# A change to a kernel

A Trainium2 kernel in raw Bass. Each change is traced through the code before it is run; then its result is given, and at the end why.

## The inputs

From the reference program:

~~~python
D_MODEL = 1024
BATCH = 1
SEQ = 512
DEPTH = 1
CHUNK = 64
LEFT_CHUNKS = 8
BAND = (LEFT_CHUNKS + 1) * CHUNK
Q_BLOCK = 128
MLA_HEADS = 8
MLA_Q_RANK = 256
MLA_KV_RANK = 128
MLA_NOPE = 64
MLA_ROPE = 32
MLA_QK = MLA_NOPE + MLA_ROPE
MLA_V = 64
ROPE_THETA = 10000.0
CA_HEADS = 8
CA_HEAD_DIM = 64
REL_CLIP = 128
D_MIX = MLA_HEADS * MLA_V + CA_HEADS * CA_HEAD_DIM
D_IN = MLA_Q_RANK + MLA_KV_RANK + MLA_ROPE + 3 * CA_HEADS * CA_HEAD_DIM
D_FF = 2816
CONV_WIDTH = 3
N_MOD = 6
EPS = 1e-6
NEG_INF = -1e30
PLE_DIM = 256
HEAD_DIM = 64
D_MIX_2 = D_MODEL
SB_HEADS = D_MIX_2 // 2 // HEAD_DIM
RET_HEADS = D_MIX_2 // 2 // HEAD_DIM
SB_WIDTH = SB_HEADS * HEAD_DIM
RET_WIDTH = RET_HEADS * HEAD_DIM
D_IN_2 = 3 * SB_WIDTH + 4 * RET_WIDTH
RET_CHUNK = 128
ROPE_BASE = 10000.0
N_EXPERTS = 32
TOP_K = 4
D_EXPERT = D_MODEL
SWIGLU_LIMIT = 7.0
SWIGLU_ALPHA = 1.702
MOE_BLOCK = 128
_drawn_inputs = setup_inputs
def setup_inputs(seed=0):
    out = dict(first_inputs(seed))
    for name, value in second_inputs(seed + 1).items():
        if name != "x":
            out[name + "_2"] = value
    return out
def setup_inputs(seed=0):
    import zlib
    import numpy as np
    out = dict(_drawn_inputs(seed))
    spreads = {}
    factors = {'g_q_latent': 5.261,
     'g_mla_q': 4.086,
     'g_mla_k': 5.913,
     'g_ca_q': 3.649,
     'g_ca_k': 4.397,
     'sb_q_gain_2': 4.136,
     'sb_k_gain_2': 4.453,
     'ret_q_gain_2': 3.098,
     'ret_k_gain_2': 3.193,
     'ret_gn_gain_2': 3.277,
     'ret_gn_bias_2': 8.282,
     'b_up_gate_2': 7.199,
     'b_down_2': 8.0,
     'g_ple_norm_2': 200.0,
     'b_router_2': 3.619}
    for name, (base, spread) in spreads.items():
        noise = np.random.default_rng([zlib.crc32(name.encode()), seed]).standard_normal(out[name].shape)
        drawn = base * np.exp(spread * noise) if base else spread * noise
        out[name] = __import__('jax').numpy.asarray(drawn.astype(out[name].dtype))
    for name, factor in factors.items():
        out[name] = (out[name] * factor).astype(out[name].dtype)
    return out
~~~

## The kernel

This version passes the check below. Parts that the changes do not touch are left out, as marked.

~~~python
import numpy as np
import concourse.bass as bass
from concourse import mybir
FP = mybir.dt.float32
BF = mybir.dt.bfloat16
FR = mybir.dt.float32r
I32 = mybir.dt.int32
U32 = mybir.dt.uint32
ALU = mybir.AluOpType
ACT = mybir.ActivationFunctionType
AX = mybir.AxisListType.X
P = 128
S = 512
NT = S // P
D = 1024
KT = D // P
# ... lines 17 to 26 left out
NE = 32
MAXSLOT = 50
# ... lines 29 to 34 left out
SPLIT = list(range(HALVES))
# ... lines 36 to 66 left out
               ("tok_high", np.tile(2 * P * (np.arange(NT) // 2), (P, 1))),
               ("trash", TRASH + p[:, None]), ("no_trash", -(TRASH + p[:, None])), ("pmod", np.tile((p % 32)[:, None], (1, P)))]),
    ]
    where, cols, packs = {}, [], {}
    at = 0
# ... lines 72 to 78 left out
    return where, packs, np.concatenate(cols, axis=1).astype(np.float32)
def program(nc, g, out):
    where, packs, _ = constants()
    BASE = 16512
    KB = 1024
    names = [0]
    def at(off, shape, dt=FP, name=None):
        names[0] += 1
        return nc.alloc_sbuf_tensor_at(f"{name or 't'}_{names[0]}", shape, dt, offset=BASE + int(off))
# ... lines 88 to 95 left out
    def take_C(shape, dt=FP, name=None):
# ... lines 97 to 115 left out
    R = 112 * KB
# ... lines 117 to 138 left out
    bias = at(R + 40 * KB, [P, H, 2 * P], name="bias")
# ... lines 140 to 216 left out
    xeT = [at(R + 52 * KB, [P, KT, P], FR, name="xeT_hi"), at(R + 91 * KB + 512, [P, KT, P], FR, name="xeT_lo")]
# ... lines 218 to 221 left out
    pick = at(R + 80 * KB, [P, NT, P], BF, name="pick")
    found3 = at(R + 81 * KB, [P, NT, 3 + 3 * NE], BF, name="found3")
    last_hot = at(R + 80 * KB, [P, S], name="last_hot")
    bias3 = at(R + 82 * KB, [3 * NE, 2 * D], BF, name="bias3")
# ... lines 226 to 229 left out
    def cc(n):
        return conc[:, where[n][0]:where[n][0] + where[n][1]]
    T = [96 * KB]
    def take_T(shape, dt=FP, name=None):
        t = at(T[0], shape, dt, name)
        T[0] += -(-int(np.prod(shape[1:])) * (2 if dt == BF else 4) // 32) * 32
        return t
    logits = take_T([P, NT, NE], name="logits")
    top8 = take_T([P, NT, 8], name="top8")
# ... lines 239 to 245 stand in the diff
    nblk = take_T([P, 4, NE], name="nblk")
# ... lines 247 to 262 stand in the diff
    bank = [nc.alloc_psum_tensor(f"bank{i}", [P, 512], FP) for i in range(8)]
    xo = [at(R + (48 + 4 * i) * KB, [P, D], name=f"xo{i}") for i in range(2)]
    fgate = [at(R + (56 + 4 * i) * KB, [P, D], name=f"fgate{i}") for i in range(2)]
    hn_d = nc.dram_tensor("hn_rows", [S + P, D], FP).ap()
    acc_d = nc.dram_tensor("moe_sum", [S + P, D], FP).ap()
    pp_d = nc.dram_tensor("ple_rows", [S, D], FP).ap()
    ext_d = nc.dram_tensor("rel_bias_ext", [H, 3 * P], FP).ap()
    def cols(w, c0, n, k0=0, kn=None):
        kn = kn or w.shape[0] // P
# ... lines 272 to 318 left out
    FIRST = (0, 1, 2, 3, 0, 1, 2, 3, 0, 2, 1, 0, 1, 3, 1, 2, 3, 1, 2)
    assert len(FIRST) == UP0
    place = [FIRST[i] if i < UP0 else (i - UP0) % 3 if i < DOWN0 else (i - DOWN0 + 2) % 3 if i < IN20 else (i - IN20) % 2 if i < OUT20
             else (3, 0, 1)[i - OUT20] for i in range(ND)]
    before = [max((j for j in range(i) if place[j] == place[i]), default=None) for i in range(ND)]
# ... lines 324 to 356 left out
    def product(label, b=None):
        if b is None:
            b = rot[0] % 8
            rot[0] += 1
        order.append((label, b))
# ... lines 362 to 446 left out
        for t in range(NT):
            product(("wout2", n, t))
    for t in range(NT):
        product(("pT", t))
    for t in range(NT):
        for n in range(2):
            product(("ple", t, n))
        for j in range(2):
# ... lines 455 to 460 stand in the diff
            product(("bd", t, n), (4, 5, 0, 2, 1, 3, 4, 5)[2 * t + n])
    uses = [0] * 8
    told = [0] * 8
    bank_of = {}
    for label, b in order:
        assert label not in bank_of, label
        uses[b] += 1
        told[b] += label[0] != "O"
        bank_of[label] = (b, uses[b], told[b])
    FU, TK = list(told), list(uses)
# ... lines 471 to 484 left out
    sem = nc.alloc_semaphore
# ... lines 486 to 491 left out
    s_xhi = sem("expert_rows_hi")
# ... lines 493 to 495 left out
    bank_full = [sem(f"bank_full{i}") for i in range(8)]
    bank_taken = [sem(f"bank_taken{i}") for i in range(8)]
    s_lin, s_empty, s_row, s_gate = sem("linear_part"), sem("empty_places"), sem("row_numbers"), sem("gates_and_rows")
    late_full = [sem(f"late_full{i}") for i in range(8)]
    late_taken = [sem(f"late_taken{i}") for i in range(8)]
    s_mset, s_bias, s_taps, s_qs, s_top8, s_ge, s_ix = (sem(n) for n in (
        "constants_set", "bias_windows", "conv_taps", "stick_q_gain", "top_values", "gate_exp", "scatter_index"))
    s_con, s_vrow, s_c, s_pos, s_rows1, s_ext, s_biasr = (sem(n) for n in (
# ... lines 504 to 527 stand in the diff
    s_out = sem("final_rows")
    s_held = sem("held")
    s_stored = [sem(f"out_stored{i}") for i in range(2)]
    chain_v, chain_a, chain_g = sem("vector_chain"), sem("scalar_chain"), sem("gpsimd_chain")
    def rows_of(nz):
        return xn_mlp if nz == 1 else xn
    def norm_cols(nz, k):
# ... lines 535 to 548 left out
    def full(eng, label):
        b, n, m = bank_of[label]
        eng.wait_ge((late_full if label in late else bank_full)[b], m)
        return bank[b]
    def taken(eng, label):
        b, n, m = bank_of[label]
        eng.wait_ge((late_taken if label in late else bank_taken)[b], n)
    def take(ins, label):
        ins.then_inc((late_taken if label in late else bank_taken)[bank_of[label][0]], 1)
# ... lines 558 to 561 left out
    def blk3(ap, n=4):
        return ap.rearrange("p (a b) -> p a b", a=n)
    def bc(ap, axis, shape):
        return ap.unsqueeze(axis).broadcast_to(shape)
    def row_bcast(ap1d, n, parts=P):
        return bass.AP(tensor=ap1d.tensor, offset=ap1d.offset, ap=[[0, parts], [1, n]])
    def slot_reg(eng, row, s, hi):
        return eng.value_load(slot_i[0:1, row, slot_at(s)],
                              min_val=0, max_val=hi)
# ... lines 571 to 586 left out
    def half_done(eng, i, h):
        if h % 2 == 0:
            eng.wait_ge(half_read[h // 2], i + 1)
        elif h < 8:
            eng.wait_ge(bank_full[UP_ORDER[h // 2]], i + (FU[UP_ORDER[h // 2]] + 1))
        else:
            eng.wait_ge(bank_full[h // 2], i + FU[h // 2])
    def top_of(h):
        return SPLIT.index(h) % TOPS
    def top_before(i, h):
        n = SPLIT.index(h)
        if isinstance(i, int):
            left = [(j, k) for j in range(i + 1) for k in SPLIT if (k < 8 or j) and (j, k) < (i, h) and top_of(k) == top_of(h)]
            return left[-1] if left else None
        return (i, SPLIT[n - TOPS]) if n >= TOPS else (i - 1, SPLIT[max(m for m in range(len(SPLIT)) if m % TOPS == n)])
    def slot_at(i):
        return slice(i, i + 1) if isinstance(i, int) else bass.ds(i, 1)
    def n_slots(eng):
        return eng.value_load(nb_i[0:1, 0:1], min_val=NE, max_val=47)
    with nc.Block() as block:
        @block.sync
        def _(sp):
# ... lines 609 to 626 left out
            def used(i):
# ... lines 628 to 630 left out
                if chunks[i][0][0] == "ada" and chunks[i][0][1] in PARTS and chunks[i][0][1] != 3:
                    sp.wait_ge(s_part, PARTS.index(chunks[i][0][1]) + 1)
# ... lines 633 to 654 left out
            for n, c in enumerate((2, 5)):
                src = v["b_ada"][0, c * D:(c + 1) * D]
                sp.dma_start(gbias[:, n, :], row_bcast(src, D)).then_inc(s_gb, 16)
# ... lines 658 to 662 left out
            sp.dma_start(conb[:, :], v["consts"][:, packs["b"][0]:packs["b"][0] + packs["b"][1]]).then_inc(s_conb, 16)
# ... lines 664 to 666 left out
            sp.dma_start(gnrow[:, 0, :], row_bcast(v["ret_gn_gain_2"][0, :], CW)).then_inc(s_gn, 16)
            sp.dma_start(gnrow[:, 1, :], row_bcast(v["ret_gn_bias_2"][0, :], CW)).then_inc(s_gn, 16)
# ... lines 669 to 671 left out
            sp.dma_start(grow_f[:, :], row_bcast(v["g_ffn_norm_2"][0, :], D)).then_inc(s_grf, 16)
            sp.dma_start(wrt[:, :, :], w["w_router_2"].rearrange("(k p) n -> p k n", p=P)).then_inc(s_wrt, 16)
            sp.dma_start(brt[:, :], row_bcast(v["b_router_2"][0, :], NE)).then_inc(s_wrt, 16)
            sp.dma_start(ptok[:, :, :], v["p_2"][0, 0].rearrange("(t p) n -> p t n", p=P)).then_inc(s_ptok, 16)
            sp.dma_start(conc[:, :], v["consts"][:, packs["c"][0]:packs["c"][0] + packs["c"][1]]).then_inc(s_conc, 16)
            sp.dma_start(bsum[:, :], v["b_up_gate_2"][0]).then_inc(s_bsum, 16)
# ... lines 678 to 693 left out
            sp.wait_ge(s_acc, 16 * NT)
            sp.wait_ge(s_xn, 4 * NT)
# ... lines 696 to 698 left out
            sp.wait_ge(s_slots, 1)
            sp.wait_ge(s_acc, 32 * NT)
            nb = n_slots(sp)
# ... lines 702 to 723 left out
        def _(pool):
            link = Chain(pool, chain_g)
            v = g
            pool.dma_start(posi[:, 0, :].unsqueeze(2), v["positions"].rearrange("a (t p) -> p t a", p=P), allow_slow_non_contiguous=True).then_inc(s_pos, 16)
            pool.dma_start(posi[:, 1, :].unsqueeze(2), v["positions_2"].rearrange("a (t p) -> p t a", p=P), allow_slow_non_contiguous=True).then_inc(s_pos, 16)
# ... lines 729 to 787 left out
            nb = n_slots(pool)
# ... lines 789 to 802 left out
        def _(act_e):
# ... lines 804 to 843 left out
            def hT_hi(nz, t):
                taken(act_e, ("xT", nz, t, 1))
                taken(act_e, ("xT", nz, t, 0))
                dst = {0: hT_top[0], 1: hTs[0], 2: hT_top[2]}[nz]
                fn(dst[:, :, t * P:(t + 1) * P], hT[:, :, t * P:(t + 1) * P], ACT.Copy).then_inc(s_thi, 1)
            def top(label, *hs_):
                for h in hs_:
# ... lines 851 to 853 left out
                    src, _, dst, _, _ = half_cols(label, h)
# ... lines 855 to 901 left out
            def out_T(kind, t):
# ... lines 903 to 907 left out
                else:
                    dst = hT_top[1][:, 0:4, cols_t] if kind == 1 else out_top[kind - 2][:, :, cols_t]
                    fn(dst, blk3(b[:, :]), ACT.Copy).then_inc(s_ohi, 1)
            act_e.nop().then_inc(s_hi, BEHIND)
# ... lines 912 to 923 left out
            for j, (a, dst) in enumerate(zip(ang, (trig1, trig2))):
                act_e.wait_ge(s_ang, j + 1)
                fn(dst[:, :, :, :], a[:, :, :, :], ACT.Sin).then_inc(s_trig, 1)
# ... lines 927 to 982 left out
            def while_attending(s):
                if 8 <= s < 12:
                    cols_t = slice((s - 8) * P, (s - 7) * P)
                    fn(hT_top[1][:, 4:8, cols_t], hT[:, 4:8, cols_t], ACT.Copy).then_inc(s_ohi, 1)
# ... lines 987 to 992 left out
            def up_hi(c, gv):
                act_e.wait_ge(ring_in[arrives[("up", c)][0]], arrives[("up", c)][1])
# ... lines 995 to 1000 left out
                fn(u_hi[gv][:, :, :], up_half(c, gv), ACT.Copy).then_inc(s_uhi, 1)
            up_hi(0, 0)
            up_hi(0, 1)
            def act_hi(k):
# ... lines 1005 to 1007 left out
                fn(act_top[k][:, :], act[:, k, :], ACT.Copy).then_inc(s_ahi, 1)
            for i in range(FB + 1):
# ... lines 1010 to 1013 left out
                if i < FB:
                    for gv, dst in ((0, cgate), (1, cval)):
# ... lines 1016 to 1023 left out
                        fn(dst[i % 2][:, :], b[:, :], ACT.Identity, scale=vec[:, VEC2 + j:VEC2 + j + 1],
                           bias=vec[:, VCB + j:VCB + j + 1]).then_inc(s_conv, 1)
# ... lines 1026 to 1064 left out
            fn(rg[:, :, :], rg[:, :, :], ACT.Silu).then_inc(s_sg, 1)
# ... lines 1066 to 1074 left out
            def embedding(t):
                for u in range(NT) if t == 0 else ():
                    label = ("pT", u)
                    b = full(act_e, label)
                    take(fn(pT[:, :, u * P:(u + 1) * P], blk3(b[:, 0:2 * P], 2), ACT.Copy), label)
# ... lines 1080 to 1082 left out
            def tiles_T(dst, k6, k7):
                for j, (b, k) in enumerate(((6, k6), (7, k7))):
                    act_e.wait_ge(bank_full[b], k)
                    fn(dst[0][:, 4 * j:4 * j + 4, :], blk3(bank[b][:, :]), ACT.Copy).then_inc(s_xhi, 1)
            def split_hi(i, *hs_):
                for h in hs_:
                    src = half_in(act_e, i, h)
                    last = top_before(i, h)
                    if last is not None:
                        half_done(act_e, *last)
                    fn(w_hi[top_of(h)][:, :], src[:, :], ACT.Copy).then_inc(s_hi, 1)
            def glu_parts(i, j):
                act_e.wait_ge(bank_full[j], FU[j] + 1 + i)
# ... lines 1096 to 1110 stand in the diff
            act_e.wait_ge(s_pp, 16 * NT)
            split_hi(0, 4, 5)
            take(fn(gatesT[:, :], full(act_e, ("gT",))[0:NE, :], ACT.Copy), ("gT",))
# ... lines 1114 to 1145 stand in the diff
            def gate_top(j):
                if j % 2:
                    act_e.wait_ge(bank_full[4 + j // 2], nb + FU[4 + j // 2])
                else:
                    act_e.wait_ge(half_read[j // 2], nb + 1)
                src = half_in(act_e, nb, GATES_AT + j)
                fn(gate_hi[j][:, :], src[:, :], ACT.Copy).then_inc(s_top, 1)
            def square(t):
                act_e.wait_ge(s_xr, 4 * NT + t + 1)
                k = 4 * NT + t
                link(fn(junk[:, :], x[:, t, :], ACT.Square, accum_out=stat[:, k:k + 1]))
                fn(stat[:, 20 + k:21 + k], stat[:, k:k + 1], ACT.Sqrt, scale=1.0 / D, bias=eps[:, 0:1]).then_inc(s_sq, 1)
            def columns(t):
                label = ("xT", 4, t, 0)
                b = full(act_e, label)
                for k in range(4):
                    ins = fn(hT[:, k, t * P:(t + 1) * P], b[:, k * P:(k + 1) * P], ACT.Copy, scale=norm_cols(4, k)[0])
# ... lines 1163 to 1165 left out
                fn(hT_top[3][:, 0:4, cols_t], hT[:, 0:4, cols_t], ACT.Copy).then_inc(s_thi, 1)
                taken(act_e, ("xT", 4, t, 1))
                fn(hT_top[3][:, 4:8, cols_t], hT[:, 4:8, cols_t], ACT.Copy).then_inc(s_thi, 1)
# ... lines 1169 to 1194 left out
        def _(pe):
            mm = nc.tensor.matmul
            def acquire(label):
                b, n, m = bank_of[label]
                if n > 1:
                    pe.wait_ge((late_taken if label in late else bank_taken)[b], n - 1)
                return bank[b]
            def publish(ins, label):
                ins.then_inc((late_full if label in late else bank_full)[bank_of[label][0]], 1)
# ... lines 1204 to 1209 left out
            def norm(nz, between=None):
                for t in range(NT):
                    if between:
                        between(t)
                    pe.wait_ge(s_xn, nz * NT + t + 1)
# ... lines 1215 to 1298 left out
            pe.nop().then_inc(half_read[4], 1)
            pe.nop().then_inc(half_read[5], 1)
# ... lines 1301 to 1312 left out
            def part_T(c):
                pe.wait_ge(s_part, PARTS.index(c) + 1)
# ... lines 1315 to 1318 left out
            def part_rows(c):
                pe.wait_ge(s_part, PARTS.index(c) + 1)
# ... lines 1321 to 1436 left out
            pe.wait_ge(s_kd, 1)
            pe.wait_ge(s_rqd, NT)
            for n in range(NT):
# ... lines 1440 to 1448 left out
                if n:
                    pe.wait_ge(s_st, n)
# ... lines 1451 to 1473 left out
            def embedding(t):
                taken(pe, ("pT", t))
                for n in range(2):
                    b = acquire(("ple", t, n))
                    for k in range(2):
                        ins = mm(b[:, :], pT[:, k, t * P:(t + 1) * P], w_ple[:, k, n * CW:(n + 1) * CW], start=k == 0, stop=k == 1)
                    publish(ins, ("ple", t, n))
            pe.wait_ge(s_ptok, 16)
            for t in range(NT):
                b = acquire(("pT", t))
                for j in range(2):
                    ins = tr(b[:, j * P:(j + 1) * P], ptok[:, t, j * P:(j + 1) * P])
                publish(ins, ("pT", t))
            norm(3, embedding)
            pe.wait_ge(s_wrt, 32)
            b = acquire(("router",))
            for t in range(NT):
                hT_stands(3, t)
# ... lines 1492 to 1513 stand in the diff
            def find(i, k7):
                pe.wait_ge(bank_taken[7], k7)
                pe.wait_ge(s_pick, i + 1)
                for t in range(NT):
                    ins = mm(bank[7][:, 0:3 + 3 * NE], pick[:, t, :], found3[:, t, :], start=t == 0, stop=t == NT - 1)
                ins.then_inc(bank_full[7], 1)
            def turn(src, k6, k7):
                for b, k, j in ((6, k6, 0), (7, k7, 1)):
                    pe.wait_ge(bank_taken[b], k)
                    for m in range(4):
                        ins = tr(bank[b][:, m * P:(m + 1) * P], src[:, (4 * j + m) * P:(4 * j + m + 1) * P])
                    ins.then_inc(bank_full[b], 1)
            def fill(b, lhs, bcol, i, h0):
                hi, lo = lhs
                if bcol is not None:
                    mm(bank[b][:, :], hot[:, :], bias3[:, bcol:bcol + CW], start=True, stop=False)
                for h in (h0, h0 + 1):
                    pe.wait_ge(s_lo, split_no(i, h))
                    wh, wl = (a[:, :].rearrange("p (k n) -> p k n", k=KT // 2) for a in (w_hi[top_of(h)], w_lo[h]))
                    for k in range(KT // 2):
# ... lines 1534 to 1536 left out
                        ins = mm(bank[b][:, :], lo[:, kk, :], wh[:, k, :], start=False, stop=kk == KT - 1)
                    ins.then_inc(half_read[h // 2] if h == h0 else bank_full[b], 1)
            def up(i, j):
                if j == 0:
                    pe.wait_ge(bank_taken[6], TK[6] + 1 if isinstance(i, int) else 2 * i + TK[6])
                    pe.wait_ge(bank_taken[7], 3 * i + (TK[7] + 2))
                    pe.wait_ge(s_hotu, i + 1)
                c = UP_ORDER[j]
                pe.wait_ge(bank_taken[c], TK[c] + i)
                fill(c, xeT, c * CW, i, 2 * j)
            def down(i, at_, h0, k6, k7):
                pe.wait_ge(bank_taken[6], k6)
                pe.wait_ge(bank_taken[7], k7)
                for n in range(2):
                    pe.wait_ge(bank_taken[4 + n], TK[4 + n] + i)
                    fill(4 + n, eaT, None, at_, h0 + 2 * n)
            def turn_ea(i, k6, k7):
# ... lines 1554 to 1566 stand in the diff
            turn(rows, TK[6] + 1, TK[7] + 4)
            pe.wait_ge(s_slots, 1)
            nb = n_slots(pe)
            with pe.Fori(1, nb) as i:
                up(i, 0)
                turn_ea(i - 1, 2 * i + TK[6], 3 * i + (TK[7] + 2))
                up(i, 1)
                up(i, 2)
                find(i + 2, 3 * i + (TK[7] + 3))
                up(i, 3)
                pe.wait_ge(s_got, 16 * i + 32)
                turn(rows, 2 * i + (TK[6] + 1), 3 * i + (TK[7] + 4))
                down(i - 1, i, 8, 2 * i + (TK[6] + 1), 3 * i + (TK[7] + 3))
            turn_ea(nb - 1, 2 * nb + TK[6], 3 * nb + (TK[7] + 2))
            down(nb - 1, nb, 0, 2 * nb + (TK[6] + 1), 3 * nb + (TK[7] + 3))
# ... lines 1582 to 1587 left out
            def rows_T(t):
                pe.wait_ge(s_xn, 4 * NT + t + 1)
# ... lines 1590 to 1614 left out
        def _(dve):
            link = Chain(dve, chain_v)
            ve = nc.vector
            dve.nop().then_inc(s_lo, BEHIND)
            tt, ts, stt = ve.tensor_tensor, ve.tensor_scalar, ve.scalar_tensor_tensor
            def norm(nz, columns=None, then=None):
# ... lines 1621 to 1631 left out
                for t in range(NT):
                    k = nz * NT + t
                    dve.wait_ge(s_sq, k + 1)
# ... lines 1635 to 1639 left out
                    if nz == 3:
                        link(ts(xn[t % 2][:, :], x[:, t, :], stat[:, 40 + k:41 + k], None, ALU.mult))
                        tt(xn[t % 2][:, :], xn[t % 2][:, :], grow_f[:, :], ALU.mult).then_inc(s_xn, 1)
                    else:
                        ts(rows_of(nz)[t % 2][:, :], x[:, t, :], stat[:, 40 + k:41 + k], None, ALU.mult).then_inc(s_xn, 1)
# ... lines 1645 to 1656 left out
            def hT_lo(nz, t):
# ... lines 1658 to 1660 left out
                tt(lo[:, :, cols_t], hT[:, :, cols_t], hi[:, :, cols_t].bitcast(FP), ALU.subtract).then_inc(s_tlo, 1)
            def low(label, *hs_):
                for h in hs_:
                    dve.wait_ge(s_top, half_no[label, h] + 1)
                    src, dst, hi, _, _ = half_cols(label, h)
                    tt(dst, src, hi.bitcast(FP), ALU.subtract).then_inc(s_low, 1)
            def out_low(kind, t):
                cols_t = slice(t * P, (t + 1) * P)
                dve.wait_ge(s_ohi, 4 * kind + t + 1)
                if kind == 0:
                    tt(hT_low[:, 4:8, cols_t], hT[:, 4:8, cols_t], hT_top[1][:, 4:8, cols_t].bitcast(FP), ALU.subtract).then_inc(s_olo, 1)
# ... lines 1672 to 1709 left out
            def attention(kind, PR, PT, o, also=None):
                for s in range(4 * H + OT_LAG[kind] + 1):
                    if s < 4 * H:
# ... lines 1713 to 1715 left out
                        if kind == 0:
# ... lines 1717 to 1725 left out
                            ve.tensor_reduce(c, L[:, 0:n], AX, ALU.max, negate=True).then_inc(s_max, 1)
                        elif kind == 1:
# ... lines 1728 to 1730 left out
                            ts(c, c, hs[:, 3 * 32 + s:3 * 32 + s + 1], None, ALU.mult).then_inc(s_max, 1)
# ... lines 1732 to 1737 left out
                    if 0 <= i < 4 * H and i % H == H - 1:
# ... lines 1739 to 1751 left out
                        dve.nop().then_inc(s_o, 1)
# ... lines 1753 to 1760 left out
            ve.tensor_copy(srep[:, :, :], bc(cvec[:, :], 2, [P, KT, P])).then_inc(s_srep, 1)
# ... lines 1762 to 1768 left out
            for j, (a, inv, hw) in enumerate(((ang[0], inv1, ROPE // 2), (ang[1], inv2, HD // 2))):
# ... lines 1770 to 1780 left out
                ts(a[:, :, :, :], a[:, :, :, :], 3.1415925, -3.1415925, ALU.min, ALU.max).then_inc(s_ang, 1)
# ... lines 1782 to 1844 left out
            shape = [P, NT, hw]
# ... lines 1846 to 1876 left out
            def while_chunked(s):
                nope, rope_ = kv[:, :, :, HD:2 * HD], kv[:, :, :, 2 * HD:]
                q1, q2 = mq[:, :, :, NOPE:NOPE + hw], mq[:, :, :, NOPE + hw:]
                wide = [P, NT, H, hw]
# ... lines 1881 to 1941 left out
            dve.wait_ge(s_gb, 32)
# ... lines 1943 to 1949 left out
            stt(mod[:, 32:40], mod[:, 32:40], 1.0, vec[:, VGM:VGM + 8], ALU.add, ALU.mult).then_inc(s_mod, 1)
            def residual(name, gate, ahead=(None, None)):
                for n in range(2):
                    if ahead[n]:
                        ahead[n]()
                    for t in range(NT):
# ... lines 1956 to 1958 left out
                        if gate is None:
                            take(tt(xs, b[:, :], xs, ALU.add), label)
                            taken(dve, label)
                            if n:
                                dve.nop().then_inc(s_xr, 1)
# ... lines 1964 to 1972 left out
            dve.nop().then_inc(s_xr, NT)
            residual("wout", gate_a, (lambda: low(("wout", 1), 0), lambda: low(("wout", 1), 1)))
            norm(1)
            def up_lo(c, gv):
                dve.wait_ge(s_uhi, 2 * c + gv + 1)
                tt(u_lo[gv][:, :, :], up_half(c, gv), u_hi[gv][:, :, :].bitcast(FP), ALU.subtract).then_inc(s_ulo, 1)
            up_lo(0, 0)
            up_lo(0, 1)
            def act_lo(k):
                dve.wait_ge(s_ahi, k + 1)
                tt(act_low[:, k, :], act[:, k, :], act_top[k][:, :].bitcast(FP), ALU.subtract).then_inc(s_alo, 1)
            for i in range(FB + 1):
# ... lines 1985 to 1988 left out
                if i < FB:
# ... lines 1990 to 2003 left out
                    dve.nop().then_inc(s_taps, 1)
# ... lines 2005 to 2022 left out
            dve.wait_ge(s_conb, 16)
# ... lines 2024 to 2049 left out
            for t in range(NT):
                taken(dve, ("rT", 0, t))
                link(tt(rk3[:, t], rk3[:, t], bc(cb("kdec"), 2, [P, H, HD]), ALU.mult))
                tt(rqdT[:, :, t * P:(t + 1) * P], rT[0][:, :, t * P:(t + 1) * P], blk3(cb("qdec")), ALU.mult).then_inc(s_rqd, 1)
            dve.wait_ge(s_rqd, NT)
            dve.nop().then_inc(s_kd, 1)
            attention(2, PR2, PT2, o2)
            dve.wait_ge(s_gn, 32)
            dve.wait_ge(s_sg, 1)
            dmat = cb("dmat").rearrange("p (h i) -> p h i", h=H)
            for n in range(NT):
# ... lines 2061 to 2068 left out
                if n < NT - 1:
# ... lines 2070 to 2085 left out
                    dve.nop().then_inc(s_st, 1)
# ... lines 2087 to 2095 left out
                ve.tensor_copy(hs[:, (9 + n) * 32 + 8:(9 + n) * 32 + 32], st[:, 0:1].broadcast_to([P, 24])).then_inc(s_ms, 1)
# ... lines 2097 to 2113 left out
            dve.wait_ge(s_bsum, 16)
            for c in range(2):
                part_ = slice(c * D, (c + 1) * D)
                for k in range(3):
                    b3 = bias3[k * NE:(k + 1) * NE, part_]
                    if k:
                        left, before = (bsum, btmp) if k == 1 else (brem, bsum)
                        back3 = before[:, :] if k == 1 else before[:, part_]
                        link(ve.tensor_tensor(brem[:, part_], left[:, part_], back3, ALU.subtract))
                    link(ve.tensor_copy(b3, (brem if k else bsum)[:, part_]))
                    if k < 2:
                        link(ve.tensor_copy(bsum[:, part_] if k else btmp[:, :], b3))
            dve.nop().then_inc(s_b3, 1)
            low(("wout2", 1), 0)
            residual("wout2", None, (None, lambda: low(("wout2", 1), 1)))
            dve.wait_ge(s_grf, 16)
            norm(3)
            def split_lo(i, *hs_):
                for h in hs_:
# ... lines 2133 to 2197 stand in the diff
                    dve.wait_ge(s_got, got)
                ve.tensor_copy(idx_in[:, :], idx_f[:, 1:2]).then_inc(s_idx, 1)
            b = full(dve, ("rank",))
            link(ve.tensor_copy(cntp[:, :], b[:, NT * NE:(NT + 1) * NE]))
# ... lines 2202 to 2224 stand in the diff
                e_ = ea[:, j * CW:(j + 1) * CW]
                dve.wait_ge(bank_taken[2 + j], TK[2 + j] + 1 + i)
                ts(el[j][:, :], el[j][:, :], -6.0, 8.0, ALU.max, ALU.min).then_inc(s_lin, 1)
                dve.wait_ge(s_lin, 4 * i + (2 * j + 1))
# ... lines 2229 to 2253 stand in the diff
            hot_row(hot, 1, s_hotu)
            split_lo(1, 2, 3)
            nb = n_slots(dve)
# ... lines 2257 to 2275 stand in the diff
            link(ve.tensor_copy(idx_f[:, 2:3], idx_all[:, bass.ds(nb - 1, 1)]))
            ts(last_hot[:, :], cc("iota"), idx_f[:, 2:3], None, ALU.is_equal).then_inc(s_lhot, 1)
            def gate_low(j):
                dve.wait_ge(s_top, len(half_no) + j + 1)
                tt(w_lo[GATES_AT + j][:, :], stage[GATES_AT + j][:, :], gate_hi[j][:, :].bitcast(FP), ALU.subtract).then_inc(s_low, 1)
            def add(t):
                dve.wait_ge(s_back[t], 16)
                for n in range(2):
# ... lines 2284 to 2286 left out
                    take(tt(xs, b[:, :], xs, ALU.add), label)
                taken(dve, label)
                dve.nop().then_inc(s_xr, 1)
            def scaled(t):
                k = 4 * NT + t
                dve.wait_ge(s_sq, k + 1)
# ... lines 2293 to 2295 left out
                ts(xn[t % 2][:, :], x[:, t, :], stat[:, 40 + k:41 + k], None, ALU.mult).then_inc(s_xn, 1)
            def columns(t):
# ... lines 2298 to 2303 left out
                for j in range(2):
                    dve.wait_ge(s_thi, 3 * NT + 2 * t + j + 1)
                    ks = slice(4 * j, 4 * j + 4)
                    tt(hT_low[:, ks, cols_t], hT[:, ks, cols_t], hT_top[3][:, ks, cols_t].bitcast(FP), ALU.subtract).then_inc(s_tlo, 1)
# ... lines 2308 to 2356 left out
~~~

## The check

Each version is built for the chip and then run in the instruction-level simulator with its race detector on. The run must end, and the outputs must be finite and agree with the reference within bounds. A version can fail by a data race, a semaphore race, a deadlock, NaN or inf, wrong values, a read of memory that it has not written, or a refusal by the build. The simulator fills memory that was never written with NaN and refuses most reads of bytes that still belong to an earlier tile. The race detector takes semaphore waits and drains, with what follows from them, as order. Queue order serves between TensorE's matmuls and transposes, except in the row-tile case below; on another engine it does not order a compute instruction's write after an earlier compute instruction's read, whatever the distance. It also counts as data races, when nothing orders them, two engines on one PSUM bank and 32-partition quadrant, reads included; two matmuls from different row tiles of one tiling mode into one bank and quadrant; and two Pool instructions in which different Q7 cores both read or both write the same 16 partitions, the cores being counted from each operand's start partition. A wait on an engine's compute instruction covers its earlier compute instructions. Most reads of SBUF or PSUM bytes last written under another tensor's name are refused, padding included.

## Change 1, to the kernel above

~~~diff
--- before.py
+++ after.py
@@ -239,7 +239,7 @@
     topi = take_T([P, NT, 8], U32, name="topi")
     topf = take_T([P, NT, 8], name="topf")
     gate4 = take_T([P, NT, 4], name="gate4")
-    chosen = take_T([P, NT, NE], name="chosen")
+    chosen = take_T([P, NT, NE], BF, name="chosen")
     gate_of = take_T([P, NT, NE], name="gate_of")
     rank = take_T([P, NT, NE], name="rank")
     eqk = take_T([P, NT, NE], name="eqk")
@@ -247,16 +247,20 @@
     ends = take_T([P, NE], name="ends")
     slot_f = take_T([P, 3, MAXSLOT], name="slot_f")
     slot_i = take_T([P, 3, MAXSLOT], I32, name="slot_i")
-    cmp = at(R + 56 * KB, [P, MAXSLOT, NE], name="cmp")
+    eq4 = at(R + 91 * KB + 512, [P, NT, 4, NE], name="eq4")
+    cmp = at(64 * KB, [P, MAXSLOT, NE], name="cmp")
     picked = take_T([P, 3 + 3 * NE], name="picked")
     gates = take_T([P, MAXSLOT], name="gates")
     idx_f = take_T([P, 4], name="idx_f")
     idx_all = take_T([P, MAXSLOT], I32, name="idx_all")
     idx_in = take_T([P, 1], I32, name="idx_in")
+    place_of = take_T([P, NT], name="place_of")
+    gate3 = take_T([P, 3], name="gate3")
     idx_out = take_T([P, 1], I32, name="idx_out")
     hot = take_T([3 * NE, P], BF, name="hot")
     nb_i = take_T([P, 1], I32, name="nb_i")
-    ones = take_T([P, P], name="ones")
+    ones = take_T([P, P], BF, name="ones")
+    tri = take_T([P, P], BF, name="tri")
     cntp = take_T([P, NE], name="cntp")
     brt = take_T([P, NE], name="brt")
     assert T[0] <= 104 * KB, T[0]
@@ -455,6 +459,7 @@
             product(("xT", 3, t, j))
     product(("router",))
     product(("rank",))
+    product(("rows0",), 5)
     product(("gT",), 6)
     for t in range(NT):
         for n in range(2):
@@ -504,24 +509,26 @@
         "consts_in", "vectors_in", "c_in", "positions_in", "gain_rows_in", "bias_ext_in", "bias_windows_in"))
     s_x = [sem(f"x_in{t}") for t in range(NT)]
     s_part = sem("modulation_part")
-    s_ext2, s_gb, s_conb, s_gn, s_grf, s_wrt, s_ptok, s_conc, s_bsum = (sem(n) for n in (
-        "bias_ext_out", "gate_bias_in", "consts_b_in", "group_norm_rows_in", "ffn_gain_row_in", "router_in", "p_in",
+    s_gb, s_conb, s_gn, s_grf, s_wrt, s_ptok, s_conc, s_bsum = (sem(n) for n in (
+        "gate_bias_in", "consts_b_in", "group_norm_rows_in", "ffn_gain_row_in", "router_in", "p_in",
         "consts_c_in", "expert_bias_in"))
     s_kz = sem("ca_keys_zeroed")
     s_ang, s_trig, s_srep = sem("angles"), sem("trig"), sem("silu_c_rep")
-    s_mod, s_sq, s_xn, s_hTv = sem("modulation"), sem("x_rms"), sem("x_normed"), sem("hT_vector")
+    s_mod, s_sq, s_xn = sem("modulation"), sem("x_rms"), sem("x_normed")
     s_ms, s_rt, s_nrm = sem("head_mean_square"), sem("head_rms"), sem("head_normed")
     s_max, s_P, s_pv = sem("row_max"), sem("probs"), sem("pv_done")
     s_msk = sem("stick_masked")
     s_o = sem("attention_out")
     s_conv, s_cg, s_act, s_xr = sem("conv_done"), sem("gate_silu"), sem("mlp_act"), sem("x_updated")
-    s_rqd, s_kd, s_rS, s_st, s_sg = sem("rqd"), sem("k_decayed"), sem("ret_scores"), sem("ret_state"), sem("ret_gate")
+    s_rqd, s_kd, s_st, s_sg = sem("rqd"), sem("k_decayed"), sem("ret_state"), sem("ret_gate")
     s_zero, s_zd, s_acc = sem("zeros"), sem("zeros_out"), sem("moe_sum_init")
     s_hn = [sem(f"hn_rows_out{i}") for i in range(2)]
     s_route, s_slots, s_b3 = sem("routes"), sem("slot_table"), sem("expert_bias_split")
     s_pick, s_idx, s_got, s_hotu, s_gates = (sem(n) for n in (
         "pick_built", "gather_index", "rows_gathered", "hot_up", "gates_of_experts"))
     s_scat = sem("scattered")
+    s_place, s_gcol = sem("places_in_slot"), sem("gates_of_slot")
+    s_tri, s_found = sem("triangle_and_ones"), sem("tokens_and_gates")
     s_bdn = sem("down_bias_in")
     s_back = [sem(f"sum_back{t}") for t in range(NT)]
     s_last, s_lhot = sem("last_rows"), sem("last_hot")
@@ -1096,15 +1103,26 @@
                 fn(ea[:, j * CW:(j + 1) * CW], bank[j][:, :], ACT.Sigmoid, scale=1.702)
                 act_e.wait_ge(bank_full[2 + j], FU[2 + j] + 1 + i)
                 fn(el[j][:, :], bank[2 + j][:, :], ACT.Identity, bias=one[:, 0:1]).then_inc(bank_taken[2 + j], 1)
+            def place(s):
+                k = slot_reg(act_e, 0, s, NE - 1)
+                act_e.wait_ge(s_pick, s)
+                fn(place_of[:, :], rank[:, :, bass.ds(k, 1)], ACT.Identity, bias=slot_f[:, 2, slot_at(s)]).then_inc(s_place, 1)
+                return k
+            def gate_column(s, k, k7):
+                act_e.wait_ge(bank_taken[7], k7)
+                fn(gate3[:, :], picked[:, 3:].rearrange("p (k e) -> p e k", k=3)[:, bass.ds(k, 1), :], ACT.Copy,
+                   accum_out=gates[:, slot_at(s)]).then_inc(s_gcol, 1)
             def output(i, n, scattered=None):
                 if n == 0:
                     act_e.wait_ge(s_scat, scattered)
-                    act_e.wait_ge(s_gate, 2 * i + 2)
+                    act_e.wait_ge(s_gcol, i + 1)
                 act_e.wait_ge(bank_full[4 + n], FU[4 + n] + 1 + i)
                 act_e.nop().then_inc(s_held, 1)
                 fn(ey[:, n * CW:(n + 1) * CW], bank[4 + n][:, :], ACT.Copy,
                    scale=gates[:, bass.ds(i, 1)]).then_inc(bank_taken[4 + n], 1)
             act_e.wait_ge(s_b3, 1)
+            act_e.wait_ge(s_conc, 16)
+            fn(tri[:, :], cc("tri"), ACT.Copy).then_inc(s_tri, 1)
             split_hi(0, 0, 1, 2, 3)
             act_e.wait_ge(s_top8, 1)
             fn(gate4[:, :, :], gate4[:, :, :], ACT.Exp).then_inc(s_ge, 1)
@@ -1114,32 +1132,43 @@
             for t in range(NT):
                 for n in range(2):
                     take(fn(bdg[:, t, n * CW:(n + 1) * CW], full(act_e, ("bd", t, n))[:, :], ACT.Copy), ("bd", t, n))
+            act_e.wait_ge(bank_taken[7], TK[7] + 1)
+            fn(gate3[:, :], picked[:, 3::NE], ACT.Copy, accum_out=gates[:, 0:1]).then_inc(s_gcol, 1)
             tiles_T(xeT, FU[6] + 1, FU[7] + 2)
-            split_hi(0, 6, 7)
+            act_e.wait_ge(s_slots, 1)
+            k = place(1)
+            split_hi(0, 6)
+            gate_column(1, k, TK[7] + 3)
+            k = place(2)
+            split_hi(0, 7)
             glu_parts(0, 0)
-            split_hi(1, 0, 1)
+            split_hi(1, 0)
+            gate_column(2, k, TK[7] + 4)
+            split_hi(1, 1)
+            tiles_T(xeT, FU[6] + 2, FU[7] + 5)
             glu_parts(0, 1)
-            tiles_T(xeT, FU[6] + 2, FU[7] + 5)
             split_hi(1, 2, 3)
-            act_e.wait_ge(s_slots, 1)
             nb = n_slots(act_e)
             with act_e.Fori(1, nb) as i:
                 split_hi(i, 4, 5, 6, 7)
                 tiles_T(eaT, 2 * i + (FU[6] + 1), 3 * i + (FU[7] + 3))
+                k = place(i + 2)
                 split_hi(i, 8, 9)
                 glu_parts(i, 0)
                 split_hi(i, 10, 11)
+                gate_column(i + 2, k, 3 * i + (TK[7] + 4))
                 split_hi(i + 1, 0, 1)
+                tiles_T(xeT, 2 * i + (FU[6] + 2), 3 * i + (FU[7] + 5))
                 glu_parts(i, 1)
-                tiles_T(xeT, 2 * i + (FU[6] + 2), 3 * i + (FU[7] + 5))
+                split_hi(i + 1, 2)
                 output(i - 1, 0, 16 * i)
-                split_hi(i + 1, 2, 3)
+                split_hi(i + 1, 3)
                 output(i - 1, 1)
             tiles_T(eaT, 2 * nb + (FU[6] + 1), 3 * nb + (FU[7] + 3))
             fn(stat[:, 95:96], eps[:, 0:1], ACT.Sqrt)
             def last_rows(n):
                 if n == 0:
-                    act_e.wait_ge(s_gate, 2 * nb)
+                    act_e.wait_ge(s_gcol, nb)
                 act_e.wait_ge(bank_full[4 + n], nb + FU[4 + n])
                 act_e.nop().then_inc(s_held, 1)
                 fn(ea[:, n * CW:(n + 1) * CW], bank[4 + n][:, :], ACT.Copy, scale=gates[:, bass.ds(nb - 1, 1)]).then_inc(s_last, 1)
@@ -1492,22 +1521,22 @@
                 for k in range(KT):
                     ins = mm(b[:, t * NE:(t + 1) * NE], hT[:, k, t * P:(t + 1) * P], wrt[:, k, :], start=k == 0, stop=k == KT - 1)
             publish(ins, ("router",))
-            pe.wait_ge(s_conc, 16)
+            pe.wait_ge(s_tri, 1)
             pe.wait_ge(s_route, 1)
             b = acquire(("rank",))
             for t in range(NT + 1):
                 for j in range(min(t + 1, NT)):
-                    ins = mm(b[:, t * NE:(t + 1) * NE], cc("tri") if j == t else ones[:, :], chosen[:, j, :], start=j == 0, stop=j == min(t, NT - 1))
+                    ins = mm(b[:, t * NE:(t + 1) * NE], tri[:, :] if j == t else ones[:, :], chosen[:, j, :], start=j == 0, stop=j == min(t, NT - 1))
             publish(ins, ("rank",))
             pe.wait_ge(s_gates, 1)
             b = acquire(("gT",))
             for t in range(NT):
                 ins = tr(b[0:NE, t * P:(t + 1) * P], gate_of[:, t, :])
             publish(ins, ("gT",))
-            def down_bias():
+            def down_bias(ts_):
                 taken(pe, ("gT",))
                 pe.wait_ge(s_bdn, 16)
-                for t in range(NT):
+                for t in ts_:
                     for n in range(2):
                         b = acquire(("bd", t, n))
                         publish(mm(b[:, :], gatesT[:, t * P:(t + 1) * P], bdn[:, n * CW:(n + 1) * CW], start=True, stop=True), ("bd", t, n))
@@ -1554,13 +1583,21 @@
                 for j in range(2):
                     pe.wait_ge(bank_taken[j], TK[j] + 1 + i)
                 turn(ea, k6, k7)
+            pe.wait_ge(s_pick, 1)
+            b = acquire(("rows0",))
+            for t in range(NT):
+                ins = mm(b[:, 0:3], pick[:, t, :], found3[:, t, 0:3], start=t == 0, stop=t == NT - 1)
+            publish(ins, ("rows0",))
+            down_bias((0,))
+            pe.wait_ge(s_found, 1)
             find(0, TK[7])
-            down_bias()
+            down_bias((1, 2, 3))
             pe.wait_ge(s_got, 16)
             turn(rows, TK[6], TK[7] + 1)
+            up(0, 0)
             find(1, TK[7] + 2)
-            for j in range(3):
-                up(0, j)
+            up(0, 1)
+            up(0, 2)
             find(2, TK[7] + 3)
             up(0, 3)
             pe.wait_ge(s_got, 32)
@@ -2133,65 +2170,55 @@
                     dve.wait_ge(s_hi, split_no(i, h))
                     tt(w_lo[h][:, :], stage[h][:, :], w_hi[top_of(h)][:, :].bitcast(FP), ALU.subtract).then_inc(s_lo, 1)
             split_lo(0, 0, 1, 2)
-            dve.wait_ge(s_wrt, 32)
+            dve.wait_ge(s_conc, 16)
+            ve.tensor_copy(found3[:, :, 0], cc("tok_high"))
+            ve.tensor_copy(found3[:, :, 1], cc("tok_low"))
+            ve.memset(found3[:, :, 2], 1.0)
+            ve.memset(ones[:, :], 1.0)
+            ts(hot[:, :], cc("pmod")[0:3 * NE, :], 0.0, None, ALU.is_equal).then_inc(s_hotu, 1)
+            dve.wait_ge(s_wrt, 48)
             b = full(dve, ("router",))
             take(tt(logits[:, :, :], b[:, 0:NT * NE].rearrange("p (t e) -> p t e", t=NT), bc(brt[:, :], 1, [P, NT, NE]), ALU.add), ("router",))
             taken(dve, ("router",))
             for t in range(NT):
                 link(ve.max(top8[:, t, :], logits[:, t, :]))
-                link(ve.max_index(topi[:, t, :], top8[:, t, :], logits[:, t, :]))
+                ve.max_index(topi[:, t, :], top8[:, t, :], logits[:, t, :])
+            tt(gate4[:, :, :], top8[:, :, 0:4], top8[:, :, 0:1].broadcast_to([P, NT, 4]), ALU.subtract).then_inc(s_top8, 1)
+            dve.wait_ge(s_top8, 1)
             link(ve.tensor_copy(topf[:, :, :], topi[:, :, :]))
-            tt(gate4[:, :, :], top8[:, :, 0:4], top8[:, :, 0:1].broadcast_to([P, NT, 4]), ALU.subtract).then_inc(s_top8, 1)
-            split_lo(0, 3)
+            wide = [P, NT, 4, NE]
+            link(tt(eq4[:, :, :, :], cc("iota")[:, 0:NE].unsqueeze(1).unsqueeze(1).broadcast_to(wide),
+                    topf[:, :, 0:4].unsqueeze(3).broadcast_to(wide), ALU.is_equal))
+            by_expert = eq4[:, :, :, :].rearrange("p t k e -> p t e k")
+            ve.tensor_reduce(chosen[:, :, :], by_expert, AX, ALU.max).then_inc(s_route, 1)
             dve.wait_ge(s_ge, 1)
             link(ve.reduce_sum(den[:, 0:4], gate4[:, :, :], axis=AX))
             link(ve.reciprocal(den[:, 0:4], den[:, 0:4]))
             link(tt(gate4[:, :, :], gate4[:, :, :], bc(den[:, 0:4], 2, [P, NT, 4]), ALU.mult))
-            dve.wait_ge(s_conc, 16)
-            shape = [P, NT, NE]
-            experts = bc(cc("iota")[:, 0:NE], 1, shape)
-            link(ve.tensor_copy(found3[:, :, 0], cc("tok_high")))
-            link(ve.tensor_copy(found3[:, :, 1], cc("tok_low")))
-            link(ve.memset(found3[:, :, 2], 1.0))
-            for k in range(4):
-                eq = chosen if k == 0 else eqk
-                link(tt(eq[:, :, :], experts, topf[:, :, k:k + 1].broadcast_to(shape), ALU.is_equal))
-                gk = gate4[:, :, k:k + 1].broadcast_to(shape)
-                if k == 0:
-                    link(tt(gate_of[:, :, :], eq[:, :, :], gk, ALU.mult))
-                else:
-                    link(tt(chosen[:, :, :], chosen[:, :, :], eqk[:, :, :], ALU.add))
-                    link(tt(eqk[:, :, :], eqk[:, :, :], gk, ALU.mult))
-                    link(tt(gate_of[:, :, :], gate_of[:, :, :], eqk[:, :, :], ALU.add))
-            link(ve.memset(ones[:, :], 1.0))
-            dve.nop().then_inc(s_route, 1)
+            dve.wait_ge(s_route, 1)
+            link(tt(eq4[:, :, :, :], eq4[:, :, :, :], gate4[:, :, :].unsqueeze(3).broadcast_to(wide), ALU.mult))
+            link(ve.tensor_reduce(gate_of[:, :, :], by_expert, AX, ALU.add))
             dve.nop().then_inc(s_gates, 1)
             parts3 = [found3[:, :, 3 + k * NE:3 + (k + 1) * NE] for k in range(3)]
-            for k in range(3):
-                left = eqk if k else gate_of
-                link(ve.tensor_copy(parts3[k], left[:, :, :]))
-                if k < 2:
-                    link(tt(eqk[:, :, :], left[:, :, :], parts3[k], ALU.subtract))
-            def build(s_, i):
-                if s_ is None:
-                    e = first = 0
-                else:
-                    e = slot_reg(dve, 0, s_, NE - 1)
-                    first = slot_reg(dve, 2, s_, 3 * P)
-                tt(pick[:, :, :], bc(cc("iota")[:, bass.ds(first, P)], 1, [P, NT, P]), rank[:, :, bass.ds(e, 1)].broadcast_to([P, NT, P]),
+            def build(i):
+                dve.wait_ge(s_place, i)
+                tt(pick[:, :, :], bc(cc("iota")[:, 0:P], 1, [P, NT, P]), place_of[:, :].unsqueeze(2).broadcast_to([P, NT, P]),
                    ALU.is_equal).then_inc(s_pick, 1)
+            def rest_T(dst, n):
+                for j, b in enumerate((6, 7)):
+                    dve.wait_ge(s_xhi, n + j + 1)
+                    k = slice(4 * j, 4 * j + 4)
+                    tt(dst[1][:, k, :], blk3(bank[b][:, :]), dst[0][:, k, :].bitcast(FP), ALU.subtract).then_inc(bank_taken[b], 1)
             def found(i, k):
-                e = 0 if isinstance(i, int) and i == 0 else slot_reg(dve, 0, i, NE - 1)
+                if i is not None:
+                    dve.wait_ge(s_gcol, i)
                 dve.wait_ge(bank_full[7], k)
                 ve.tensor_copy(picked[:, :], bank[7][:, 0:3 + 3 * NE]).then_inc(bank_taken[7], 1)
-                return e
-            def index(i, e, k, got):
+            def index(i, k, got):
                 dve.wait_ge(bank_taken[7], k)
                 stt(idx_f[:, 0:1], picked[:, 2:3], cc("no_trash"), picked[:, 1:2], ALU.mult, ALU.add).then_inc(s_empty, 1)
                 dve.wait_ge(s_empty, i + 1)
                 ts(idx_f[:, 1:2], idx_f[:, 0:1], picked[:, 0:1], cc("trash"), ALU.add, ALU.add).then_inc(s_row, 1)
-                three_parts = picked[:, 3:].rearrange("p (k e) -> p e k", k=3)
-                ve.reduce_sum(gates[:, slot_at(i)], three_parts[:, bass.ds(e, 1), :], axis=AX).then_inc(s_gate, 1)
                 dve.wait_ge(s_row, i + 1)
                 ve.tensor_copy(idx_all[:, slot_at(i)], idx_f[:, 1:2]).then_inc(s_gate, 1)
                 if got is not None:
@@ -2202,23 +2229,40 @@
             take(tt(rank[:, :, :], b[:, 0:NT * NE].rearrange("p (t e) -> p t e", t=NT), chosen[:, :, :], ALU.mult), ("rank",))
             taken(dve, ("rank",))
             link(ts(rank[:, :, :], rank[:, :, :], -1.0, None, ALU.add))
-            build(None, 0)
+            tt(pick[:, :, :], bc(cc("iota")[:, 0:P], 1, [P, NT, P]), rank[:, :, 0:1].broadcast_to([P, NT, P]), ALU.is_equal).then_inc(s_pick, 1)
+            for k in range(3):
+                left = eqk if k else gate_of
+                link(ve.tensor_copy(parts3[k], left[:, :, :]))
+                if k < 2:
+                    link(tt(eqk[:, :, :], left[:, :, :], parts3[k], ALU.subtract))
+            dve.nop().then_inc(s_found, 1)
+            b = full(dve, ("rows0",))
+            take(ve.tensor_copy(picked[:, 0:3], b[:, 0:3]), ("rows0",))
+            taken(dve, ("rows0",))
+            stt(idx_f[:, 0:1], picked[:, 2:3], cc("no_trash"), picked[:, 1:2], ALU.mult, ALU.add).then_inc(s_empty, 1)
+            dve.wait_ge(s_empty, 1)
+            ts(idx_f[:, 1:2], idx_f[:, 0:1], picked[:, 0:1], cc("trash"), ALU.add, ALU.add).then_inc(s_row, 1)
+            dve.wait_ge(s_row, 1)
+            ve.tensor_copy(idx_in[:, :], idx_f[:, 1:2]).then_inc(s_idx, 1)
+            ve.tensor_copy(idx_all[:, 0:1], idx_f[:, 1:2]).then_inc(s_gate, 1)
             for k in range(1, 4):
                 link(ts(nblk[:, k, :], cntp[:, :], float(k * P), None, ALU.is_gt))
             link(tt(nblk[:, 0, :], nblk[:, 1, :], nblk[:, 2, :], ALU.add))
             link(tt(nblk[:, 0, :], nblk[:, 0, :], nblk[:, 3, :], ALU.add))
             link(ts(nblk[:, 0, :], nblk[:, 0, :], 1.0, None, ALU.add))
             link(ve.tensor_tensor_scan(ends[:, :], one[:, 0:1].broadcast_to([P, NE]), nblk[:, 0, :], 0.0, ALU.mult, ALU.add))
-            e = found(0, FU[7] + 1)
-            index(0, e, TK[7] + 1, None)
+            found(None, FU[7] + 1)
+            split_lo(0, 3)
             shape = [P, MAXSLOT, NE]
+            dve.wait_ge(s_acc, 16 * NT)
             link(tt(cmp[:, :, :], bc(ends[:, :], 1, shape), bc(cc("slots"), 2, shape), ALU.is_le))
             link(ve.reduce_sum(slot_f[:, 0, :], cmp[:, :, :], axis=AX))
             link(ts(slot_f[:, 0, :], slot_f[:, 0, :], NE - 1.0, None, ALU.min))
             link(tt(cmp[:, :, :], cmp[:, :, :], bc(ends[:, :], 1, shape), ALU.mult))
+            rest_T(xeT, 0)
             link(ve.tensor_reduce(slot_f[:, 1, :], cmp[:, :, :], AX, ALU.max))
             link(tt(slot_f[:, 2, :], cc("slots"), slot_f[:, 1, :], ALU.subtract))
-            link(ts(slot_f[:, 2, :], slot_f[:, 2, :], float(P), None, ALU.mult))
+            link(ts(slot_f[:, 2, :], slot_f[:, 2, :], -float(P), None, ALU.mult))
             link(ve.tensor_copy(slot_i[:, :, :], slot_f[:, :, :]))
             ve.tensor_copy(nb_i[:, :], ends[:, NE - 1:NE]).then_inc(s_slots, 1)
             def glu(i, j):
@@ -2229,25 +2273,18 @@
                 stt(el[j][:, :], e_, S_MAX, el[j][:, :], ALU.min, ALU.mult).then_inc(s_lin, 1)
                 dve.wait_ge(s_lin, 4 * i + (2 * j + 2))
                 stt(e_, bank[j][:, :], 7.0, el[j][:, :], ALU.min, ALU.mult).then_inc(bank_taken[j], 1)
-            def rest_T(dst, n):
-                for j, b in enumerate((6, 7)):
-                    dve.wait_ge(s_xhi, n + j + 1)
-                    k = slice(4 * j, 4 * j + 4)
-                    tt(dst[1][:, k, :], blk3(bank[b][:, :]), dst[0][:, k, :].bitcast(FP), ALU.subtract).then_inc(bank_taken[b], 1)
             def hot_row(dst, s_, s):
                 ts(dst[:, :], cc("pmod")[0:3 * NE, :], slot_f[0:3 * NE, 0, slot_at(s_)], None, ALU.is_equal).then_inc(s, 1)
             dve.wait_ge(s_slots, 1)
-            build(1, 1)
-            hot_row(hot, 0, s_hotu)
-            rest_T(xeT, 0)
+            build(1)
             split_lo(0, 4, 5)
-            e = found(1, FU[7] + 3)
-            index(1, e, TK[7] + 3, 16)
-            build(2, 2)
+            found(1, FU[7] + 3)
+            index(1, TK[7] + 3, 16)
+            build(2)
             split_lo(0, 6, 7)
             glu(0, 0)
-            e = found(2, FU[7] + 4)
-            index(2, e, TK[7] + 4, 32)
+            found(2, FU[7] + 4)
+            index(2, TK[7] + 4, 32)
             split_lo(1, 0, 1)
             glu(0, 1)
             rest_T(xeT, 2)
@@ -2257,19 +2294,19 @@
             with dve.Fori(1, nb) as i:
                 split_lo(i, 4, 5)
                 rest_T(eaT, 4 * i)
-                build(i + 2, i + 2)
-                split_lo(i, 6, 7, 8, 9)
+                split_lo(i, 6, 7)
+                build(i + 2)
+                split_lo(i, 8, 9)
+                found(i + 2, 3 * i + (FU[7] + 4))
+                index(i + 2, 3 * i + (TK[7] + 4), 16 * i + 32)
                 glu(i, 0)
-                split_lo(i, 10)
-                e = found(i + 2, 3 * i + (FU[7] + 4))
-                index(i + 2, e, 3 * i + (TK[7] + 4), 16 * i + 32)
-                split_lo(i, 11)
+                split_lo(i, 10, 11)
+                rest_T(xeT, 4 * i + 2)
+                hot_row(hot, i + 1, s_hotu)
                 split_lo(i + 1, 0, 1)
                 glu(i, 1)
-                rest_T(xeT, 4 * i + 2)
-                hot_row(hot, i + 1, s_hotu)
                 dve.wait_ge(s_scat, 16 * i)
-                dve.wait_ge(s_gate, 2 * i)
+                dve.wait_ge(s_gate, i)
                 ve.tensor_copy(idx_out[:, :], idx_all[:, bass.ds(i - 1, 1)]).then_inc(s_ix, 1)
                 split_lo(i + 1, 2, 3)
             rest_T(eaT, 4 * nb)
~~~

### Trace

1. Inventory, in diff order.
   - Allocations: `chosen` and `ones` become BF. `eq4` goes at R+91.5 KB and `cmp` moves to 64 KB. `place_of`, `gate3` and `tri` are new.
   - Products: `rows0` is placed on bank 5 before the `bd` products.
   - Semaphores: `s_ext2`, `s_hTv`, `s_rS` go. `s_place`, `s_gcol`, `s_tri`, `s_found` come.
   - ACT: `place`, `gate_column`, a `tri` copy and a slot-0 gate sum are added. `split_hi` and `tiles_T` are reordered and the `s_gate` waits become `s_gcol`.
   - PE: rank uses `tri`. `rows0` is computed, `down_bias` is split in two, and `up(0, 0)` moves before `find(1, ...)`.
   - DVE prologue: the `s_conc` wait and the `found3`, `ones` and `hot` writes move up. The wait on `s_wrt` changes from 32 to 48, and routing is done through `eq4`.
   - DVE slots: `build`, `found` and `index` lose the expert register. `rows0` gives slot 0's index, `-float(P)` is stored in `slot_f` row 2, and the loop is reordered.

2. Space in T. `chosen` falls from 512 to 256 bytes, and so does `ones`. `tri` adds 256, and `place_of` and `gate3` add 32 each. Net: -256 - 256 + 256 + 64 = -192 bytes, so the assertion on `T[0]` is no tighter. `eq4` is 4\*4\*32\*4 = 2048 bytes at the start of `xeT_lo`. Its last DVE use is linked before `rest_T(xeT, 0)` writes those bytes. `cmp` is 50\*32\*4 = 6400 bytes at 64 KB and waits for `s_acc` at 16\*NT. The owner of 64 KB is in left-out lines, so nothing is concluded there.

3. `s_tri` and the rank product. ACT waits `s_conc`, copies `tri` and increments `s_tri`. PE waits `s_tri` at 1. `ones` is a DVE write before `chosen`. The `tensor_reduce` that writes `chosen` increments `s_route`, which PE waits for, and a wait on an engine's compute instruction covers its earlier compute instructions. The values 0 and 1 are exact in BF, and the sums are in fp32 PSUM. The reduction into BF is a max over 0/1 values, not an addition. This closes.

4. The new first block on DVE: `dve.wait_ge(s_conc, 16)` is met by the `conc` DMA. The three `found3` parts, `ones` and `hot` touch disjoint bytes. `hot` increments `s_hotu` to 1, which `up(0, 0)` needs. `hot_row(hot, 1, s_hotu)` gives 2 for `i` = 1. In the loop, `i` raises it to `i + 2` for `up(i + 1)`. The counts agree.

5. The wait `dve.wait_ge(s_wrt, 48)`. Does `s_wrt` reach 48? The printed increments are:
   - `sp.dma_start(wrt[:, :, :], ...).then_inc(s_wrt, 16)`, giving 16.
   - `sp.dma_start(brt[:, :], ...).then_inc(s_wrt, 16)`, giving 32.

   The semaphore is named `router_in`, and its two operands are the router weights and router bias. The old DVE wait was 32, and PE still has `pe.wait_ge(s_wrt, 32)` before using `wrt`. The Trainium skill's DMA page says a DMA's landing is told by its full increment of 16, so two DMAs give exactly 32.

6. Could a third increment exist? The diff changes no line of the sync block and adds no `then_inc(s_wrt, ...)` anywhere. A third DMA in a left-out line would have to be in the old program already. PE's 32 would then be a count that any two of three transfers might fill, unless the third were issued later under some order. The same-semaphore warning on that page covers such partial fills. Nothing printed names a third operand. On the printed lines the maximum is 32 and the threshold 48 is never met.

7. Consequence by hand. DVE finishes `split_lo(0, 0, 1, 2)`, the constants and `hot`, then stops at 48.
   - PE passes its own 32, publishes `("router",)` and waits at `pe.wait_ge(s_route, 1)`. The increment sits on the DVE `tensor_reduce` after the stop.
   - ACT copies `tri`, goes through `split_hi(0, 0, 1, 2, 3)` and waits at `act_e.wait_ge(s_top8, 1)`, which is also behind the stop.
   - SP waits for `s_slots`, incremented by DVE much later.

   None of these can raise `s_wrt`. The run cannot end.

8. Slot 0 apart from that. PE waits `s_pick` 1, publishes `rows0` and then `down_bias((0,))`. `("bd", 0, 1)` on bank 5 needs `rows0` taken, and DVE takes it before `found(None, FU[7] + 1)`. The index wait `s_row` 1 covers the reads of `picked[:, 0:3]` before `found` rewrites it. No cycle appears here.

9. `s_place` and `place_of`. `place(1)` waits `s_pick` 1 and increments `s_place` to 1, and `build(1)` waits 1 and raises `s_pick` to 2. `place(2)` waits 2, so `build(1)` has read the old values. In the loop with `i` = 1, `place(3)` waits 3, after `build(2)`. At a middle trip `i` = 20, `place(22)` waits 22, reached by `build(21)`. At the last, `place(nb + 1)` waits `nb + 1`. The sign in row 2 is negative, so `rank - first` compared with iota 0..127 equals the old comparison.

10. `s_gcol` and `picked`. The slot-0 sum gives 1. `found(1, ...)` waits 1, so ACT has read `picked`. `gate_column(1)` gives 2, and `found(2)` waits 2. `output(i - 1, 0)` waits for `s_gcol` at `i`, which means the gates of slot `i - 1`. `s_gate` is now one per slot, and `dve.wait_ge(s_gate, i)` covers `idx_all` column `i - 1`. These agree.

11. Shapes of the ACT calls. `gate_column` reads [P, 1, 3] into [P, 3], and `place` reads [P, 4, 1] into [P, 4]. The element counts match. Whether the builder wants equal ranks is not shown, so a refusal remains a small possibility.

12. Weighing. The unreachable wait of step 5 holds on every schedule and stops the run before any of the new routing executes. The other traced handshakes balance, and the rank question and the unseen owner of 64 KB are only possibilities. The forecast is a hang: DVE waits for 48 on a semaphore that gets 32, with PE, ACT and SP behind it.

Verdict before the run: it deadlocks (chance of passing: 4 in 100).

### Result

The version deadlocked.

~~~text
DeadlockException: Deadlock detected!
simulate(): machine quiescent with 6 timeline(s) still parked — deadlock:
  The program has branches, so an instruction said to be still to come may never run.
  Core 0: DVE is stuck at I-11003 (EventSemaphore, just before kernel.py:2181): router_in (Sem197) is 32 and must be >= 48. Everything found on this core that adds to it has run; SP I-456 (DMACopy, kernel.py:681) is the last in program order.
  Core 0: PE is stuck at I-7806 (EventSemaphore, just before kernel.py:1529): routes (Sem229) is 0 and must be >= 1. DVE I-11024 (TensorReduce, kernel.py:2193) would add 1, but comes 13 instructions after I-11003, where DVE is stuck.
  Core 0: ACT is stuck at I-2358 (Activation, kernel.py:1128): top_values (Sem178) is 0 and must be >= 1. DVE I-11018 (TensorTensor, kernel.py:2186) would add 1, but comes 10 instructions after I-11003, where DVE is stuck.
  Core 0: SP is stuck at I-479 (EventSemaphore, just before kernel.py:612): slot_table (Sem230) is 0 and must be >= 1. DVE I-11105 (TensorCopy, kernel.py:2267) would add 1, but comes 57 instructions after I-11003, where DVE is stuck.
  Core 0: PL is stuck at I-733 (RegisterMove, just before kernel.py:775): gather_index (Sem233) is 0 and must be >= 1. DVE I-11064 (TensorCopy, kernel.py:2246) would add 1, but comes 34 instructions after I-11003, where DVE is stuck; 3 more instructions would add to it.
~~~

## Trying a fix

Step 5 found this fault: `router_in` is `s_wrt`, whose two DMAs, for `wrt` and `brt`, give 32, while DVE I-11003 waits for 48. The message reports every found adder as run. The threshold itself must return to 32, the count that PE uses.

~~~diff
--- before.py
+++ after.py
@@ -2177,5 +2177,5 @@
             ve.memset(ones[:, :], 1.0)
             ts(hot[:, :], cc("pmod")[0:3 * NE, :], 0.0, None, ALU.is_equal).then_inc(s_hotu, 1)
-            dve.wait_ge(s_wrt, 48)
+            dve.wait_ge(s_wrt, 32)
             b = full(dve, ("router",))
             take(tt(logits[:, :, :], b[:, 0:NT * NE].rearrange("p (t e) -> p t e", t=NT), bc(brt[:, :], 1, [P, NT, NE]), ALU.add), ("router",))
~~~

Two increments of 16 meet the threshold exactly, and 32 still means that both router DMAs have landed before `brt` is read. No space or other count changes. The new routing now runs for the first time. The owner of the bytes under `cmp`, the earlier writes of `ones` and `hot`, and the unequal ranks in `place` are unproven, but the printed handshakes balance, so passing is likely. Chance of passing: 84 in 100.

The patched version passed the check.

The run confirms that 32 is reached and that the rest of the change passes in the simulator; the patched version was not run on a chip. The patch cures the fault: the wait still covers both router loads, adds no order beyond them and gives up no part of the change. The owner of the bytes under `cmp` and the operand ranks in `place`, left open in the forecast, gave no fault in this run. No other printed place needs mending.

## Why change 1 failed

The deciding rule is the code's own arithmetic: a wait for at least a count is met only if the increments on that semaphore can add up to it. The DMA page of the Trainium skill adds that the full count is what tells that data has landed. Before the change, DVE waited for exactly that sum. A chip would hang too, because the skill's hang page names an unsatisfiable semaphore wait as a usual cause.

The trace in hindsight. The forecast was right and reached by the true cause. Steps 5 and 7 decided it, and both hold.

Step 6 rested partly on left-out lines, since a third increment could not be excluded by print. The message settles it, because the semaphore stood at 32 with all the adders that were found already run. Step 7 left out the Pool queue, which the message shows parked as well.

Two doubts are settled for this check by the patched version, which keeps both places and passed: the owner of 64 KB where `cmp` now lies (step 2), and whether the builder accepts the operand ranks (step 11).

To carry over. When a change alters the threshold of a wait on a DMA semaphore, add up the increments on that semaphore (16 for each load here) and compare the sum with the new number. A threshold above the sum stops that engine and every engine that waits for its later work.
